# A change to a kernel

A Trainium2 kernel in raw Bass. Each change is traced through the code before it is run; then its result is given, and at the end why.

## The inputs

From the reference program:

~~~python
D_MODEL = 2048
BATCH = 1
SEQ = 256
DEPTH = 2
CHUNK = 64
N_A_LAYERS = DEPTH // 2
N_B_LAYERS = DEPTH - N_A_LAYERS
HG_KDIM = 128
HG_HEADS = D_MODEL // HG_KDIM
HG_VDIM = D_MODEL // HG_HEADS
HG_FDIM = HG_HEADS * HG_KDIM
HG_BLOCK = CHUNK // 4
FOX_HDIM = 128
FOX_HEADS = D_MODEL // FOX_HDIM
Q_BLOCK = 128
FORGET_BIAS_INIT = 2.0
EPS = 1e-6
DEPTH_2 = 1
RNN_WIDTH = D_MODEL
RNN_BLOCKS = 16
CONV_WIDTH = 4
RG_C = 8.0
N_HEADS = 16
HEAD_DIM = D_MODEL // N_HEADS
KV_RANK = 512
IDX_HEADS = 16
IDX_DIM = 64
TOPK_MAX = 256
PEER_HEADS = 8
PEER_KEYS = 128
PEER_EXPERTS = PEER_KEYS * PEER_KEYS
PEER_QDIM = 256
PEER_TOPK = 16
PEER_CHUNK = 128
SPLITS = (RNN_WIDTH, N_HEADS * HEAD_DIM, KV_RANK, IDX_HEADS * IDX_DIM, IDX_DIM, IDX_HEADS, D_MODEL, D_MODEL)
IN_WIDTH = sum(SPLITS)
_drawn_inputs = setup_inputs
def setup_inputs(seed=0):
    out = dict(first_inputs(seed))
    for name, value in second_inputs(seed + 1).items():
        if name != "x":
            out[name + "_2"] = value
    return out
def setup_inputs(seed=0):
    import zlib
    import numpy as np
    out = dict(_drawn_inputs(seed))
    spreads = {}
    factors = {'k_norm_w': 3.372,
     'b_q_norm_w': 3.721,
     'b_out_norm_w': 2.962,
     'rg_ba_2': 19.397,
     'rg_bx_2': 11.483,
     'kv_norm_g_2': 4.129,
     'idx_ln_g_2': 3.333,
     'idx_ln_b_2': 5.631,
     'conv_b_2': 3.027,
     'norm_ffn_g_2': 3.403}
    for name, (base, spread) in spreads.items():
        noise = np.random.default_rng([zlib.crc32(name.encode()), seed]).standard_normal(out[name].shape)
        drawn = base * np.exp(spread * noise) if base else spread * noise
        out[name] = __import__('jax').numpy.asarray(drawn.astype(out[name].dtype))
    for name, factor in factors.items():
        out[name] = (out[name] * factor).astype(out[name].dtype)
    return out
~~~

## The kernel

This version passes the check below. Parts that the changes do not touch are left out, as marked.

~~~python
from contextlib import ExitStack
import concourse.bass as bass
from concourse import mybir
ALU = mybir.AluOpType
ACT = mybir.ActivationFunctionType
AX = mybir.AxisListType
F32 = mybir.dt.float32
F32R = mybir.dt.float32r
I32 = mybir.dt.int32
U32 = mybir.dt.uint32
ds = bass.ds
P = 128
D = 2048
T = 256
KC = D // P
NT = T // P
HEADS = 16
PAIRS = HEADS // 2
G = 2 * P
W2 = 2 * T
EPS = 1e-6
HD_SCALE = float(P) ** -0.5
LEVELS = 7
SC = P + T
NEG = -1e30
TAKEN = -3.3e38
KV_RANK = 512
RC = KV_RANK // P
IDX_HEADS = 16
IDX_DIM = 64
TOPK = min(256, T // 4)
RG_C = 8.0
PEER_HEADS = 8
PEER_TOPK = 16
SLOTS_PER_TOKEN = PEER_HEADS * PEER_TOPK
BJ = 32
BLOCKS = P // BJ
TG = T // BJ
FH = KC // 2
PRM = {}
# ... lines 41 to 48 left out
NPRM = PRM["idx_b"] + 1
UNITS = {"A": 64, "OA": 16, "FG": 1, "F": 64, "OF": 16, "X": 13, "C": 64, "OC": 16, "Q": 16,
         "U0": 32, "U1": 32, "V0": 32, "U2": 32, "V1": 32, "U3": 32, "V2": 32, "V3": 32}
BASE = {}
# ... lines 53 to 56 left out
ALL_UNITS = _n
PEER_ORDER = [(_k[0], int(_k[1])) for _k in UNITS if _k[0] in "UV"]
PER_PAIR = 8
RAW = 4
NORM_AT = {"A": 0, "F": 1, "C": 2, "Q": 3}
SPLIT_AT = {"A": 0, "F": 8, "C": 24, "Q": 32}
MIX_AT = {"A": 0, "F": PAIRS, "C": 2 * PAIRS}
def past_zero(value):
    return not isinstance(value, int) or value > 0
def unit(i, c, per_unit, more):
    return i * (PER_PAIR * per_unit) + (c * per_unit + more)
def program(nc, x_fm, prm_h, f_bias_h, w_in_a, w_out_a, w_fgate, w_kv, w_in_b, w_out_b, w_latent, w_ikey, w_iquery, w_in_c,
            rg_wa, rg_wx, w_uk, w_uv, w_out_c, w_q, keys1, keys2, peer_u, peer_v, out):
    ctx = ExitStack()
    with ctx:
        def sb_in(stack, name, shape, dt=F32):
            return stack.enter_context(nc.sbuf_tensor(name, shape, dt))
        def sem(name):
            return ctx.enter_context(nc.semaphore(name))
        def sb(name, shape, dt=F32):
            return sb_in(ctx, name, shape, dt)
# ... lines 78 to 99 left out
        B = [ctx.enter_context(nc.psum_tensor(f"bank{b}", [P, 512], F32)) for b in range(8)]
        w_loaded = [sem(f"w_loaded{s}") for s in range(RAW)]
        hi_ready = sem("hi_ready")
        lo_ready = sem("lo_ready")
        mm_done = sem("mm_done")
# ... lines 105 to 124 left out
        def per_stage(stage, names):
            return {n: sem(f"{stage}_{n}") for n in names.split()}
# ... lines 127 to 136 left out
        sQ = per_stage("Q", "keys_in kt_done kt_ready qp_ready sc_done sc_ready sub_ready gexp_ready routed rt_done "
                            "ghi_ready slots_ready z_read pairs_ready g_done g_read gated ah_ready al_ready x_added "
                            "zsq_ready zss_done zrs_ready y_ready stored")
        m = ExitStack()
# ... lines 141 to 143 left out
        QL = [sb_in(m, f"QL{n}", [P, W2]) for n in range(LEVELS + 1)]
        KL = [sb_in(m, f"KL{n}", [P, W2]) for n in range(LEVELS + 1)]
        TL = [sb_in(m, f"TL{n}", [P, W2 >> n]) for n in range(LEVELS)]
        lmask = sb_in(m, "lmask", [P, LEVELS, P // 2])
        AT = sb_in(m, "AT", [P, 2 * NT, P])
# ... lines 149 to 177 left out
        probT_f = sb_in(m, "probT_f", [P, 2, SC])
        fz = [(prob_f if n < 3 else probT_f)[0:HEADS, :, :].rearrange("p a b -> p (a b)")[:, (n % 3) * T:(n % 3 + 1) * T]
              for n in range(5)]
        nmax_f = sb_in(m, "nmax_f", [P, 4])
# ... lines 182 to 261 left out
        def col(name, j):
            return prm[:, ds(j + PRM[name], 1)] if not isinstance(j, int) else prm[:, PRM[name] + j:PRM[name] + j + 1]
        def chunk(t, j, n=1):
            return t[:, ds(j, n), :].rearrange("p k t -> p (k t)")
        def halves(t, h):
            return t.rearrange("p (b two r) -> p b two r", two=2, r=h)
        def over(t, n):
            return t.unsqueeze(2).broadcast_to([P, t.shape[1], n])
        block = ctx.enter_context(nc.Block())
        @block.sync
        def _(eng):
            def load(i, c, src):
                if past_zero(unit(i, c, 2, 2 - 2 * RAW)):
                    eng.wait_ge(lo_ready, unit(i, c, 2, 2 - 2 * RAW))
                    eng.sem_inc(sp_passed, 1)
                eng.dma_start(raw[:, c % RAW, :], src).then_inc(w_loaded[c % RAW], 16)
            def one(w, n):
                return w[ds(n, 1)].rearrange("o p n -> p (o n)")
            def pairs(stage, sources, more=None):
                def body(i):
                    for r, (w, at) in enumerate(sources):
                        for j in range(2):
                            load(i, BASE[stage] + 2 * r + j, one(w, i * 2 + (at + j)))
                        if r == 1 and more is not None:
                            more(i)
                body(0)
                with eng.Fori(1, PAIRS) as i:
                    body(i)
            def row(stage, w, n, first=0):
                for c in range(n):
                    load(0, BASE[stage] + first + c, one(w, c))
# ... lines 293 to 304 left out
            def small(i):
                if past_zero(i * 2):
                    eng.wait_ge(sC["kv_done"], i * 2)
                    eng.sem_inc(sp_passed, 1)
                else:
                    eng.wait_ge(sX["relu_used"], IDX_HEADS)
                for j in range(2):
                    eng.dma_start(uk[:, j], w_uk[ds(i * 2 + j, 1)].rearrange("h (c p) d -> p (h c) d", p=P)).then_inc(sC["small_in"], 16)
                    eng.dma_start(uv[:, :, j], w_uv[ds(i * 2 + j, 1)].rearrange("h (c p) d -> p (h c) d", p=P)).then_inc(sC["small_in"], 16)
                for dst, src in ((wa, rg_wa), (wx, rg_wx)):
                    eng.dma_start(dst[:, :, :], src[ds(i * 2, 2)].rearrange("n c d -> c n d")).then_inc(sC["small_in"], 16)
# ... lines 316 to 321 left out
            def block_of(name, table, b):
                with eng.Fori(0, BJ // PER_PAIR) as i:
                    for c in range(PER_PAIR):
                        load(i, BASE[f"{name}{b}"] + c, one(table, i * PER_PAIR + (b * BJ + c)))
            for name, b in PEER_ORDER:
                block_of(name, peer_u if name == "U" else peer_v, b)
            for c in range(FH):
                eng.wait_ge(sQ["y_ready"], c + 1)
# ... lines 330 to 332 left out
        def _(eng):
# ... lines 334 to 358 left out
            def low_part(i, c):
                for half in range(2):
                    k = slice(half * KC // 2, (half + 1) * KC // 2)
                    eng.wait_ge(hi_ready, i * (2 * RAW) + (2 * c + half + 1))
                    eng.tensor_tensor(wl[c % 2][:, k, :], raw[:, c % RAW, :].rearrange("p (k n) -> p k n", k=KC)[:, k, :],
                                      wh[c % 2][:, k, :].bitcast(F32), ALU.subtract).then_inc(lo_ready, 1)
            with eng.Fori(0, ALL_UNITS // RAW) as i:
                for c in range(RAW):
                    low_part(i, c)
# ... lines 368 to 370 left out
        def _(eng):
            def product(i, c, out, high, low, fresh=None):
                h_, l_ = wh[c % 2], wl[c % 2]
                for half in range(2):
                    eng.wait_ge(lo_ready, unit(i, c, 2, half + 1))
                    for k in range(half * KC // 2, (half + 1) * KC // 2):
                        if fresh is not None and k % 2 == 0:
                            eng.wait_ge(fresh[0], fresh[1] + k // 2 + 1)
                        eng.matmul(out, h_[:, k, :], high[:, k, :], start=(k == 0), stop=False)
                        eng.matmul(out, h_[:, k, :], low[:, k, :], start=False, stop=False)
                        last = eng.matmul(out, l_[:, k, :], high[:, k, :], start=False, stop=(k == KC - 1))
                    last.then_inc(mm_done, 1)
            def project(stage, s, i, high, low, fresh=None):
                for j in range(2):
                    product(i, BASE[stage] + 2 * s + j, B[s][:, j * T:(j + 1) * T], high, low, fresh if j == 0 else None)
            def product_tok(i, c, out, high, low, n=P, fresh=None):
                h_, l_ = wh[c % 2], wl[c % 2]
                for half in range(2):
                    eng.wait_ge(lo_ready, unit(i, c, 2, half + 1))
                    for k in range(half * KC // 2, (half + 1) * KC // 2):
                        if fresh is not None and k % 2 == 0:
                            eng.wait_ge(fresh[0], fresh[1] + k // 2 + 1)
                        for t in range(NT):
                            tt = slice(t * P, (t + 1) * P)
                            eng.matmul(out[t], high[:, k, tt], h_[:, k, 0:n], start=(k == 0 and t == 0), stop=False,
                                       skip_group_check=True)
                            eng.matmul(out[t], high[:, k, tt], l_[:, k, 0:n], start=False, stop=False, skip_group_check=True)
# ... lines 398 to 400 left out
            def project_tok(stage, s, i, high, low):
                for j in range(2):
                    product_tok(i, BASE[stage] + 2 * s + j, [B[s][:, t * G + j * P:t * G + (j + 1) * P] for t in range(NT)],
                                high, low)
            def norm_sum(name, g):
                eng.wait_ge(sq_ready, 8 * NORM_AT[name] + g + 1)
                for c in range(2):
                    last = eng.matmul(B[4][:, 0:T], ones[:, :], sq[:, g % 2, c * T:(c + 1) * T],
                                      start=(g == 0 and c == 0), stop=(g == KC // 2 - 1 and c == 1))
                last.then_inc(ss_done, 1)
            def out_projection(stage, mixer, name):
                for g in range(KC // 2):
                    if g >= 4:
                        eng.wait_ge(x_ready, 8 * (NORM_AT[name] - 1) + g - 3)
                    for j in range(2):
                        product(0, BASE[stage] + 2 * g + j, B[g % 4][:, j * T:(j + 1) * T], hh, hl,
                                (ol_ready, MIX_AT[mixer]) if g == 0 and j == 0 else None)
                    if g >= 1:
                        norm_sum(name, g - 1)
                norm_sum(name, KC // 2 - 1)
            def pair_loop(body):
                body(0, True)
                with eng.Fori(1, PAIRS) as i:
                    body(i, False)
            def head_sum(bank, src, done):
                eng.matmul(B[bank][:, :], ones[:, :], src[:, :], start=True, stop=True).then_inc(done, 1)
            def transpose_probs(prob, done):
                for j in range(2):
                    for a in range(3):
                        last = eng.transpose(B[6 + j][:, a * P:(a + 1) * P], prob[:, j, a * P:(a + 1) * P], ident[:, :])
                    last.then_inc(done, 1)
            def weigh_values(bank, v, probT, done):
                for j in range(2):
                    c = slice(j * P, (j + 1) * P)
                    o = j * T
                    eng.matmul(B[bank][:, o:o + P], v[:, 0, c], probT[:, j, 0:P], start=True, stop=True)
                    eng.matmul(B[bank][:, o + P:o + T], v[:, 0, c], probT[:, j, P:2 * P], start=True, stop=False)
                    last = eng.matmul(B[bank][:, o + P:o + T], v[:, 1, c], probT[:, j, 2 * P:3 * P], start=False, stop=True)
                last.then_inc(done, 1)
# ... lines 440 to 443 left out
            def a_values(i):
                eng.wait_ge(s["at_ready"], i + 1)
                eng.wait_ge(s["v_ready"], i + 1)
                for j in range(2):
                    c = slice(j * P, (j + 1) * P)
                    eng.matmul(B[4][:, j * T:j * T + P], v_a[:, 0, c], AT[:, 2 * j, :], start=True, stop=True)
                    eng.matmul(B[4][:, j * T + P:(j + 1) * T], v_a[:, 0, c], AToff[:, j, :], start=True, stop=False)
                    last = eng.matmul(B[4][:, j * T + P:(j + 1) * T], v_a[:, 1, c], AT[:, 2 * j + 1, :], start=False, stop=True)
                last.then_inc(s["o_done"], 1)
            def a_norm(i):
                eng.wait_ge(s["osq_ready"], i + 1)
                head_sum(5, osq_a, s["oss_done"])
            def a_levels(i):
# ... lines 457 to 464 left out
                for l in range(LEVELS):
                    h = 1 << l
                    bank, at = (B[5 + l // 2], (l % 2) * T) if l < 6 else (B[3], 0)
                    if l == 6:
                        eng.wait_ge(s["gate_read"], i + 1)
# ... lines 470 to 476 left out
            def a_body(i, first):
                if past_zero(i):
                    eng.wait_ge(s["fz_read"], i)
                project("A", 0, i, hh, hl, (hl_ready, SPLIT_AT["A"]) if first else None)
                if not first:
                    a_values(i - 1)
# ... lines 483 to 505 left out
            def f_transpose(i):
                eng.wait_ge(s["p_ready"], i + 1)
                transpose_probs(prob_f, s["pt_done"])
            def f_values(i):
                eng.wait_ge(s["pt_ready"], i + 1)
                eng.wait_ge(s["v_ready"], i + 1)
                weigh_values(5, v_f, probT_f, s["o_done"])
            def f_norm(i):
                eng.wait_ge(s["osq_ready"], i + 1)
                head_sum(6, osq_f, s["oss_done"])
            def f_body(i, first):
# ... lines 517 to 521 left out
                if past_zero(i):
                    eng.wait_ge(s["qn_ready"], i)
                project("F", 1, i, hh, hl, (hl_ready, SPLIT_AT["F"] + 8) if first else None)
                eng.wait_ge(s["ksq_ready"], i + 1)
                if past_zero(i):
# ... lines 527 to 562 left out
            for c in range(RC):
                product(0, u + c, B[c // 2][:, (c % 2) * T:(c % 2 + 1) * T], hh, hl, (hl_ready, SPLIT_AT["C"]) if c == 0 else None)
            product_tok(0, u + RC, [B[2][:, t * (IDX_DIM + IDX_HEADS):(t + 1) * (IDX_DIM + IDX_HEADS)] for t in range(NT)],
                        hh, hl, IDX_DIM + IDX_HEADS)
# ... lines 567 to 583 left out
            for g in range(4):
                bank = 3 if g % 2 == 0 else 0
                if g == 1:
                    eng.wait_ge(s["ckv_read"], 1)
# ... lines 588 to 604 left out
            def c_transpose(i):
                eng.wait_ge(s["p_ready"], i + 1)
                transpose_probs(prob_c, s["pt_done"])
            def c_values(i):
                eng.wait_ge(s["pt_ready"], i + 1)
                eng.wait_ge(s["v_ready"], i + 1)
                weigh_values(6, v_c, probT_c, s["o_done"])
            def c_body(i, first):
                if past_zero(i):
                    eng.wait_ge(s["xr_read"], i)
                project("C", 0, i, hh, hl)
                if not first:
                    c_transpose(i - 1)
                if past_zero(i):
                    eng.wait_ge(s["q_ready"], i)
                project("C", 1, i, hh, hl)
                eng.wait_ge(s["small_in"], (i + 1) * 96)
                eng.wait_ge(s["xc_ready"], i + 1)
                if past_zero(i):
                    eng.wait_ge(s["kT_ready"], i)
                    eng.wait_ge(s["v_ready"], i)
                for n, w in enumerate((wa, wx)):
                    for j in range(2):
                        last = eng.matmul(B[4 + n][:, j * T:(j + 1) * T], w[:, j, :], xc[:, j, :], start=True, stop=True)
                last.then_inc(s["rg_done"], 1)
                if not first:
                    c_values(i - 1)
                if past_zero(i):
                    eng.wait_ge(s["mix_ready"], i)
                project("C", 2, i, hh, hl)
                eng.wait_ge(s["ri_read"], i + 1)
                for j in range(2):
                    for c in range(RC):
                        last = eng.matmul(B[4][:, j * T:(j + 1) * T], uk[:, j, c, :], ckvT[:, c, :],
                                          start=(c == 0), stop=(c == RC - 1))
                last.then_inc(s["kv_done"], 1)
                for t in range(NT):
                    for c in range(RC):
                        last = eng.matmul(B[5][:, t * G:(t + 1) * G], ckvT[:, c, t * P:(t + 1) * P],
                                          uv[:, c].rearrange("p h d -> p (h d)"), start=(c == 0), stop=(c == RC - 1))
                last.then_inc(s["kv_done"], 1)
                if past_zero(i):
                    eng.wait_ge(s["asig_ready"], i)
                project("C", 3, i, hh, hl)
                eng.wait_ge(s["kT_ready"], i + 1)
                eng.wait_ge(s["q_ready"], i + 1)
                if past_zero(i):
                    eng.wait_ge(s["o_read"], i)
                for j in range(2):
                    for t in range(NT):
                        n = (t + 1) * P
                        last = eng.matmul(B[6 + j][:, t * P:t * P + n], qT_c[:, j, t * P:(t + 1) * P], kT_c[:, j, 0:n],
                                          start=True, stop=True)
                    last.then_inc(s["s_done"], 1)
            pair_loop(c_body)
            c_transpose(PAIRS - 1)
            c_values(PAIRS - 1)
            out_projection("OC", "C", "Q")
            s = sQ
            eng.wait_ge(s["keys_in"], 32)
            for n in range(2):
                last = eng.transpose(B[6][:, n * P:(n + 1) * P], keys[:, n, :], ident[:, :])
            last.then_inc(s["kt_done"], 1)
            def key_scores(g):
                eng.wait_ge(s["qp_ready"], g + 1)
                if g == 0:
                    eng.wait_ge(s["kt_ready"], 1)
                if past_zero(g - 1):
                    eng.wait_ge(s["sc_ready"], g - 1)
                for t in range(NT):
                    for n in range(2):
                        last = eng.matmul(B[4 + g % 2][:, (2 * t + n) * P:(2 * t + n + 1) * P],
                                          qp[:, g % 2, n, t * P:(t + 1) * P], keysT[:, n, :], start=True, stop=True)
                last.then_inc(s["sc_done"], 1)
            for g in range(PEER_HEADS):
                if past_zero(g - 3):
                    eng.wait_ge(s["qp_ready"], g - 3)
                for j in range(2):
                    product(0, BASE["Q"] + 2 * g + j, B[g % 4][:, j * T:(j + 1) * T], hh, hl,
                            (hl_ready, SPLIT_AT["Q"]) if g == 0 and j == 0 else None)
                if g >= 1:
                    key_scores(g - 1)
            key_scores(PEER_HEADS - 1)
            def spread(b, i, c):
                n = i * PER_PAIR + (b * BJ + c)
                eng.wait_ge(s["pairs_ready"], n + 1)
                if past_zero(n - 1):
                    eng.wait_ge(s["g_read"], n - 1)
                for t in range(TG):
                    last = eng.matmul(B[6 + c % 2][:, t * 2 * BJ:(t + 1) * 2 * BJ], hot_a[c % 2][:, t, :],
                                      gates_b[c % 2][:, t].rearrange("p n b -> p (n b)"), start=True, stop=True)
                last.then_inc(s["g_done"], 1)
            def dots(b, i, c):
                n = i * PER_PAIR + (b * BJ + c)
                if past_zero(n - 1):
                    eng.wait_ge(s["z_read"], n - 1)
                product(i, BASE[f"U{b}"] + c, B[4 + c % 2][:, 0:T], hh, hl)
            def u_block(b):
                def body(i):
                    for c in range(PER_PAIR):
                        if b == 0 and c < 2 and isinstance(i, int):
                            eng.wait_ge(s["sc_ready"], PEER_HEADS - 1 + c)
                        dots(b, i, c)
                        if b >= 1:
                            spread(b - 1, i, c)
                body(0)
                with eng.Fori(1, BJ // PER_PAIR) as i:
                    body(i)
            def v_block(b):
                with eng.Fori(0, 2) as f:
                    for c in range(BJ // 2):
                        k0_ = BASE[f"V{b}"] + c
                        eng.wait_ge(s["al_ready"], f * (BJ // 2) + (b * BJ + c + 1))
                        for j in range(2):
                            eng.wait_ge(lo_ready, unit(f * 2, k0_, 2, j + 1))
                            for k in range(FH):
                                if c == 0 and j == 0 and k % 2 == 0 and b >= 1:
                                    eng.wait_ge(s["x_added"], f * 4 + (8 * b - 4 + k // 2 + 1))
                                o = B[k // 2][:, (k % 2) * T:(k % 2 + 1) * T]
                                h_, l_ = wh[k0_ % 2][:, j * FH + k, :], wl[k0_ % 2][:, j * FH + k, :]
                                final = c == BJ // 2 - 1 and j == 1
                                eng.matmul(o, h_, ah[c % 2][:, j, :], start=(c == 0 and j == 0 and k % 2 == 0), stop=False,
                                           skip_group_check=True)
                                eng.matmul(o, h_, al[c % 2][:, j, :], start=False, stop=False, skip_group_check=True)
                                last = eng.matmul(o, l_, ah[c % 2][:, j, :], start=False, stop=final, skip_group_check=True)
                            last.then_inc(mm_done, 1)
                        if b == BLOCKS - 2:
                            spread(BLOCKS - 1, f * 2, c)
            u_block(0)
            eng.wait_ge(s["routed"], 1)
            for t in range(NT):
                for n in range(2):
                    eng.transpose(B[6 + t][:, n * P:(n + 1) * P], place[:, t, n, :], ident[:, :])
                last = eng.transpose(B[6 + t][:, 2 * P:3 * P], tops[:, t].rearrange("p h k -> p (h k)"), ident[:, :])
            last.then_inc(s["rt_done"], 1)
            eng.wait_ge(s["slots_ready"], 1)
            u_block(1)
            v_block(0)
            u_block(2)
            v_block(1)
            u_block(3)
            v_block(2)
            v_block(3)
            for g in range(FH):
                eng.wait_ge(s["zsq_ready"], g + 1)
                for c in range(2):
                    last = eng.matmul(B[4][:, 0:T], ones[:, :], zsq[:, g % 2, c * T:(c + 1) * T],
                                      start=(g == 0 and c == 0), stop=(g == FH - 1 and c == 1))
                last.then_inc(s["zss_done"], 1)
        @block.scalar
        def _(eng):
            def rsqrt(out, src, scale):
                eng.activation(out, src, ACT.Ln, bias=eps[0:out.shape[0], 0:1], scale=scale)
                eng.drain()
                return eng.activation(out, out, ACT.Exp, scale=-0.5)
            def high_part(i, c):
                eng.wait_ge(w_loaded[c % RAW], i * (PER_PAIR // RAW * 16) + (c // RAW + 1) * 16)
                for half in range(2):
                    k = slice(half * KC // 2, (half + 1) * KC // 2)
                    if past_zero(unit(i, c, 2, half - 3)):
                        eng.wait_ge(mm_done, unit(i, c, 2, half - 3))
                    eng.activation(wh[c % 2][:, k, :], raw[:, c % RAW, :].rearrange("p (k n) -> p k n", k=KC)[:, k, :],
                                   ACT.Copy).then_inc(hi_ready, 1)
            def square_chunks(name, g):
                n = 8 * NORM_AT[name]
                if name != "A":
                    eng.wait_ge(x_ready, n - 8 + g + 1)
                if past_zero(g - 1):
                    eng.wait_ge(ss_done, n + g - 1)
                eng.activation(sq[:, g % 2, :], chunk(xT, 2 * g, 2), ACT.Square).then_inc(sq_ready, 1)
            def stream_norm(name, outs):
                eng.wait_ge(ss_done, 8 * (NORM_AT[name] + 1))
                rsqrt(rstd[:, :], B[4][:, 0:T], 1.0 / D).then_inc(rstd_ready, 1)
                for n, dst in enumerate(outs):
                    for g in range(KC // 2):
                        eng.wait_ge(hf_ready, SPLIT_AT[name] + 8 * n + g + 1)
                        eng.activation(chunk(dst, 2 * g, 2), chunk(oT, 2 * g, 2), ACT.Copy).then_inc(hh_ready, 1)
            def outputs_high(name, first, count):
                eng.wait_ge(mm_done, 2 * (BASE[name] + 64))
                for c in range(first, first + count):
                    eng.wait_ge(mixed, MIX_AT[name] + c + 1)
                    eng.activation(chunk(hh, 2 * c, 2), chunk(oT, 2 * c, 2), ACT.Copy).then_inc(oh_ready, 1)
            def after(stage, i, c):
                return unit(i, BASE[stage] + c, 2, 2)
            def out_stage(stage, name):
                for g in range(KC // 2):
                    high_part(0, BASE[stage] + 2 * g + 2)
                    high_part(0, BASE[stage] + 2 * g + 3)
                    square_chunks(name, g)
            def pair_loop(body):
                body(0, True)
                with eng.Fori(1, PAIRS) as i:
                    body(i, False)
            eng.wait_ge(consts_ready, 1)
            eng.wait_ge(x_in, 64)
            for g in range(KC // 2):
                square_chunks("A", g)
            eng.wait_ge(lb_e_ready, 1)
            eng.activation(sp[:, 1, :], sp[:, 0, :], ACT.Exp).then_inc(lb_e_ready, 1)
            eng.wait_ge(lam_e_ready, 1)
            eng.activation(sp[:, 5, :], sp[:, 4, :], ACT.Exp, scale=-1.0).then_inc(lam_e_ready, 1)
            eng.wait_ge(lam_w_ready, 1)
            eng.activation(sp[:, 7, :], sp[:, 6, :], ACT.Ln).then_inc(lam_l_ready, 1)
            high_part(0, 0)
            high_part(0, 1)
            stream_norm("A", [hh])
            s = sA
            def a_body(i, first):
                high_part(i, 2)
                eng.wait_ge(mm_done, after("A", i, 1))
                if past_zero(i):
                    eng.wait_ge(s["f_ready"], i)
                eng.activation(f0[:, :], B[0][:, :], ACT.Sigmoid)
                eng.activation(k0[:, :], B[0][:, :], ACT.Sigmoid, scale=-1.0).then_inc(s["fz_read"], 1)
                high_part(i, 3)
                if not first:
                    eng.wait_ge(s["o_done"], i)
                    eng.activation(osq_a[:, :], B[4][:, :], ACT.Square).then_inc(s["osq_ready"], 1)
                high_part(i, 4)
                eng.wait_ge(mm_done, after("A", i, 3))
                if past_zero(i):
                    eng.wait_ge(s["lv_done"], i)
                eng.activation(q_a[:, :], B[1][:, :], ACT.Copy).then_inc(s["qz_ready"], 1)
                high_part(i, 5)
                if not first:
                    a_rstd(i - 1)
                high_part(i, 6)
                eng.wait_ge(mm_done, after("A", i, 5))
                if past_zero(i):
# ... lines 834 to 842 left out
            def a_rstd(i):
                eng.wait_ge(s["oss_done"], i + 1)
                if past_zero(i):
                    eng.wait_ge(s["o_read"], i)
                rsqrt(ors_a[:, :], B[5][:, :], 1.0 / P).then_inc(s["ors_ready"], 1)
# ... lines 848 to 863 left out
            def softmax_exp(s, i, prob, nmax, rsum):
                eng.wait_ge(s["nmax_ready"], i + 1)
                for j in range(2):
                    for t in range(NT):
                        p = prob[:, j, t * P:t * P + (t + 1) * P]
                        last = eng.activation(p, p, ACT.Exp, bias=nmax[:, 2 * j + t:2 * j + t + 1],
                                              accum_out=rsum[:, 2 * j + t:2 * j + t + 1])
                last.then_inc(s["e_done"], 1)
            def copy_probs(s, i, probT):
                if past_zero(i):
                    eng.wait_ge(s["o_done"], i)
                for j in range(2):
                    eng.wait_ge(s["pt_done"], i * 2 + j + 1)
                    last = eng.activation(probT[:, j, :], B[6 + j][:, 0:SC], ACT.Copy)
                last.then_inc(s["pt_ready"], 1)
            def f_square_out(i):
                eng.wait_ge(s["o_done"], i + 1)
                eng.activation(osq_f[:, :], B[5][:, :], ACT.Square).then_inc(s["osq_ready"], 1)
            def f_rstd_out(i):
                eng.wait_ge(s["oss_done"], i + 1)
                if past_zero(i):
                    eng.wait_ge(s["o_read"], i)
                rsqrt(ors_f[:, :], B[6][:, :], 1.0 / P).then_inc(s["ors_ready"], 1)
# ... lines 887 to 950 left out
            def index_relu(g):
                for q in range(4):
                    n = 4 * g + q
                    eng.wait_ge(s["rel_done"], n + 1)
                    if past_zero(n - 3):
                        eng.wait_ge(s["relu_used"], n - 3)
                    eng.activation(relu[:, n % 4, :], B[6 + n % 2][:, 0:SC], ACT.Relu).then_inc(s["relu_ready"], 1)
            for g in range(4):
                high_part(0, u + RC + 1 + 2 * g + 2)
                high_part(0, u + RC + 1 + 2 * g + 3)
                eng.wait_ge(mm_done, 2 * (u + RC + 1 + 2 * g + 2))
                eng.activation(qi[:, g % 2, :], B[3 if g % 2 == 0 else 0][:, :], ACT.Copy,
                               scale=float(IDX_DIM) ** -0.5).then_inc(s["qi_ready"], 1)
                if g >= 1:
# ... lines 965 to 1019 left out
            def evacuate(g):
                high_part(0, BASE["Q"] + 2 * g + 2)
                high_part(0, BASE["Q"] + 2 * g + 3)
                eng.wait_ge(mm_done, 2 * (BASE["Q"] + 2 * g + 2))
                if past_zero(g - 1):
                    eng.wait_ge(s["sc_done"], g - 1)
                eng.activation(qp[:, g % 2, :, :].rearrange("p n t -> p (n t)"), B[g % 4][:, :], ACT.Copy).then_inc(s["qp_ready"], 1)
            def keep_scores(g):
                eng.wait_ge(s["sc_done"], g + 1)
                eng.activation(S12[:, :, g, :], B[4 + g % 2][:, :].rearrange("p (t n) -> p t n", t=NT), ACT.Copy).then_inc(s["sc_ready"], 1)
# ... lines 1030 to 1034 left out
            def gate_exp(tile):
                eng.wait_ge(s["sub_ready"], tile + 1)
                t_ = tops[:, tile].rearrange("p h k -> p (h k)")
                eng.activation(t_, t_, ACT.Exp).then_inc(s["gexp_ready"], 1)
            def gelus(b, i):
                for c in range(PER_PAIR):
                    high_part(i, BASE[f"U{b}"] + c + 2)
                    eng.wait_ge(mm_done, unit(i, BASE[f"U{b}"] + c, 2, 2))
                    eng.activation(acts[b % 2][:, 0, ds(i * PER_PAIR + c, 1), :].rearrange("p o t -> p (o t)"),
                                   B[4 + c % 2][:, 0:T], ACT.Gelu).then_inc(s["z_read"], 1)
            def act_high(b, f, c):
                eng.wait_ge(mm_done, unit(f * 2, BASE[f"V{b}"] + c, 2, -2))
                eng.activation(ah[c % 2][:, :, :], acts[b % 2][:, 0, 2 * c:2 * c + 2, :], ACT.Copy).then_inc(s["ah_ready"], 1)
            def v_highs(b):
                eng.wait_ge(s["gated"], (b + 1) * BJ)
                def half(f, highs):
                    act_high(b, f, 0)
                    act_high(b, f, 1)
                    for c in range(BJ // 2):
                        if c < highs:
                            high_part(f * 2, BASE[f"V{b}"] + c + 2)
                        if c < BJ // 2 - 2:
                            act_high(b, f, c + 2)
                if b < BLOCKS - 1:
                    with eng.Fori(0, 2) as f:
                        half(f, BJ // 2)
                else:
                    half(0, BJ // 2)
                    half(1, BJ // 2 - 2)
            with eng.Fori(0, 3) as i:
                gelus(0, i)
            gate_exp(0)
# ... lines 1067 to 1072 left out
            for name, b in PEER_ORDER[1:]:
                if name == "U":
                    with eng.Fori(0, BJ // PER_PAIR) as i:
                        gelus(b, i)
                else:
                    v_highs(b)
            for g in range(FH):
                eng.wait_ge(s["x_added"], 8 * BLOCKS - 8 + g + 1)
                if past_zero(g - 1):
                    eng.wait_ge(s["zss_done"], g - 1)
# ... lines 1083 to 1086 left out
        def _(eng):
# ... lines 1088 to 1101 left out
            def outputs_low(name, first, count):
                for c in range(first, first + count):
                    eng.wait_ge(oh_ready, MIX_AT[name] + c + 1)
                    eng.tensor_tensor(chunk(hl, 2 * c, 2), chunk(oT, 2 * c, 2), chunk(hh, 2 * c, 2).bitcast(F32),
                                      ALU.subtract).then_inc(ol_ready, 1)
            def add_to_stream(stage, name):
                for g in range(KC // 2):
                    eng.wait_ge(mm_done, 2 * (BASE[stage] + 2 * g + 2))
                    eng.tensor_tensor(chunk(xT, 2 * g, 2), B[g % 4][:, :], chunk(xT, 2 * g, 2), ALU.add).then_inc(x_ready, 1)
            def pair_loop(body):
                body(0, True)
                with eng.Fori(1, PAIRS) as i:
                    body(i, False)
            eng.wait_ge(params_in, 16)
# ... lines 1116 to 1156 left out
            def decays(i):
# ... lines 1158 to 1168 left out
                for l in range(LEVELS):
# ... lines 1170 to 1177 left out
                    if l < LEVELS - 1:
                        eng.tensor_tensor(TL[l + 1][:, :], seg[:, :, 0], seg[:, :, 1], ALU.mult)
                        eng.drain()
                    else:
                        last.then_inc(s["f_ready"], 1)
            def gated_out(s, i, bank, ors, on, gate, weight, name):
                eng.wait_ge(s["ors_ready"], i + 1)
                eng.tensor_tensor(on[:, :], B[bank][:, :], ors[:, :], ALU.mult).then_inc(s["o_read"], 1)
                eng.drain()
                for j in range(2):
                    a = slice(j * T, (j + 1) * T)
                    last = eng.scalar_tensor_tensor(out=chunk(oT, i * 2 + j), in0=on[:, a], scalar=col(weight, i * 2 + j),
                                                    in1=gate[:, a], op0=ALU.mult, op1=ALU.mult)
                last.then_inc(mixed, 1)
                eng.drain()
            def a_masks(i):
# ... lines 1194 to 1199 left out
                for l in range(LEVELS):
                    h, nb = 1 << l, P >> (l + 1)
                    bank, at = (B[5 + l // 2], (l % 2) * T) if l < 6 else (B[3], 0)
                    dst = AT[:, :, :].rearrange("p n (b two r) -> p n b two r", two=2, r=h)[:, :, :, 1, :]
                    mask = lmask[:, l, :].bitcast(U32).rearrange("p (b r) -> p b r", r=h)
# ... lines 1205 to 1210 left out
            def a_body(i, first):
                decays(i)
                if not first:
                    gated_out(s, i - 1, 4, ors_a, on_a, gate_a, "a_onorm", "A")
                eng.wait_ge(s["sig_ready"], i + 1)
                eng.tensor_tensor(gate_a[:, :], B[3][:, :], sig_a[:, :], ALU.mult).then_inc(s["gate_read"], 1)
                a_masks(i)
# ... lines 1218 to 1322 left out
            eng.drain()
            with eng.Fori(0, TOPK // 8) as _:
                for t in range(NT):
                    eng.max(top8[:, t, :], iscore[:, t * P:t * P + (t + 1) * P])
# ... lines 1327 to 1336 left out
            def c_tail(i):
                eng.wait_ge(s["o_done"], i + 1)
                eng.wait_ge(s["asig_ready"], i + 1)
                eng.tensor_tensor(on_c[:, :], B[6][:, :], asig[:, :], ALU.mult).then_inc(s["o_read"], 1)
                eng.drain()
                eng.tensor_tensor(chunk(oT, i * 2, 2), on_c[:, :], mixr[:, :], ALU.add).then_inc(mixed, 1)
# ... lines 1343 to 1393 left out
                eng.drain()
                for n in range(len(src)):
                    eng.max(vals[n][:, 8:16], scratch[n])
                eng.drain()
                for n in range(len(src)):
                    eng.max_index(inds[n][:, 8:16], vals[n][:, 8:16], scratch[n])
                eng.drain()
            def route(h):
                eng.wait_ge(s["sc_ready"], h + 1)
                for n in range(4):
                    eng.tensor_copy(work[n][:, :], S12[:, n // 2, ds(h, 1), (n % 2) * P:(n % 2 + 1) * P].rearrange("p o k -> p (o k)"))
                eng.drain()
                top16([vtop[:, n, :] for n in range(4)], [itop[:, n, :] for n in range(4)], [w[:, :] for w in work],
                      [w[:, :] for w in rest])
                k = [P, PEER_TOPK, PEER_TOPK]
                eng.tensor_copy(itopf[:, :, :], itop[:, :, :])
                for t in range(NT):
                    eng.tensor_tensor(cand[:, t].rearrange("p (a b) -> p a b", a=PEER_TOPK), vtop[:, 2 * t, :].unsqueeze(2).broadcast_to(k),
                                      vtop[:, 2 * t + 1, :].unsqueeze(1).broadcast_to(k), ALU.add)
                eng.drain()
                top16([ctop[:, t, :] for t in range(NT)], [cpos[:, t, :] for t in range(NT)], [cand[:, t, :] for t in range(NT)], cand2)
                eng.tensor_scalar(cab[:, :, 0, :], cpos[:, :, :], 4, None, ALU.logical_shift_right)
                eng.tensor_scalar(cab[:, :, 1, :], cpos[:, :, :], PEER_TOPK - 1, None, ALU.bitwise_and)
                eng.drain()
                eng.tensor_copy(cabf[:, :, :, :], cab[:, :, :, :])
                eng.drain()
                for n in range(4):
                    eng.tensor_tensor(onehot[:, n], cabf[:, n // 2, n % 2, :].unsqueeze(2).broadcast_to(k),
                                      iota[:, 0:PEER_TOPK].unsqueeze(1).broadcast_to(k), ALU.is_equal)
                eng.drain()
                for n in range(4):
                    eng.tensor_tensor(onehot[:, n], onehot[:, n], itopf[:, n, :].unsqueeze(1).broadcast_to(k), ALU.mult)
                eng.drain()
                eng.tensor_reduce(epart[:, :, :], onehot[:, :], AX.X, ALU.add)
                eng.drain()
                for n in range(4):
                    eng.tensor_copy(place[:, n // 2, n % 2, ds(h * PEER_TOPK, PEER_TOPK)], epart[:, n, :])
                eng.tensor_copy(tops[:, :, ds(h, 1), :].rearrange("p t o k -> p t (o k)"), ctop[:, :, :])
                eng.drain()
            def gates(tile):
                k = [P, PEER_HEADS, PEER_TOPK]
                t_ = tops[:, tile]
                eng.tensor_copy(gsum[:, 0, :], t_[:, :, 0])
                eng.drain()
                eng.tensor_tensor(t_, t_, gsum[:, 0, :].unsqueeze(2).broadcast_to(k), ALU.subtract).then_inc(s["sub_ready"], 1)
                eng.wait_ge(s["gexp_ready"], tile + 1)
                eng.tensor_reduce(gsum[:, 0, :], t_, AX.X, ALU.add)
                eng.drain()
                eng.reciprocal(gsum[:, 1, :], gsum[:, 0, :])
                eng.drain()
                eng.tensor_tensor(t_, t_, gsum[:, 1, :].unsqueeze(2).broadcast_to(k), ALU.mult)
                eng.drain()
            def hot_rows(b, i, c):
                n = i * PER_PAIR + (b * BJ + c)
                if past_zero(n - 1):
                    eng.wait_ge(s["g_done"], n - 1)
                tt = ds(i * (PER_PAIR * TG) + c * TG, TG)
                ka, kb = [P, TG, P], [P, TG, BJ]
                eng.tensor_tensor(hot_b[:, :, :], slotT[:, 1, tt].unsqueeze(2).broadcast_to(kb),
                                  iota[:, b * BJ:(b + 1) * BJ].unsqueeze(1).broadcast_to(kb), ALU.is_equal)
                eng.tensor_tensor(hot_a[c % 2][:, :, :], slotT[:, 0, tt].unsqueeze(2).broadcast_to(ka),
                                  iota[:, :].unsqueeze(1).broadcast_to(ka), ALU.is_equal)
            def gate_rows(b, i, c):
                tt = ds(i * (PER_PAIR * TG) + c * TG, TG)
                k = [P, TG, 2, BJ]
                eng.tensor_tensor(gates_b[c % 2][:, :, :, :], hot_b[:, :, :].unsqueeze(2).broadcast_to(k),
                                  gT[:, tt, :].bitcast(F32).unsqueeze(3).broadcast_to(k), ALU.mult).then_inc(s["pairs_ready"], 1)
            def gate(b, i, c, after=None):
                n = i * PER_PAIR + (b * BJ + c)
                eng.wait_ge(s["g_done"], n + 1)
                two = B[6 + c % 2][:, :].rearrange("p (t n b) -> p t n b", n=2, b=BJ)
                eng.tensor_copy(gsums[:, :, :], two[:, :, 0, :])
                if after is not None:
                    hot_rows(*after)
                eng.drain()
                eng.tensor_tensor(gsums[:, :, :], two[:, :, 1, :], gsums[:, :, :], ALU.add).then_inc(s["g_read"], 1)
                if after is not None:
                    gate_rows(*after)
                eng.drain()
                part = acts[b % 2][:, 0, :, ds(i * (PER_PAIR * TG) + c * TG, TG)]
                eng.tensor_tensor(part, gsums[:, :, :].rearrange("p t b -> p b t"), part, ALU.mult).then_inc(s["gated"], 1)
                eng.drain()
            def gate_turns(b):
                eng.wait_ge(s["z_read"], (b + 1) * BJ)
                last_turn = BJ // PER_PAIR - 1
                with eng.Fori(0, last_turn) as i:
                    for c in range(PER_PAIR):
                        gate(b, i, c, (b, i, c + 2))
                for c in range(PER_PAIR):
                    gate(b, last_turn, c, (b, last_turn, c + 2) if c < PER_PAIR - 2 else (b + 1, 0, c + 2 - PER_PAIR))
            def act_low(b, f, c):
                eng.wait_ge(s["ah_ready"], f * (BJ // 2) + (b * BJ + c + 1))
                eng.tensor_tensor(al[c % 2][:, :, :], acts[b % 2][:, 0, 2 * c:2 * c + 2, :], ah[c % 2][:, :, :].bitcast(F32),
                                  ALU.subtract).then_inc(s["al_ready"], 1)
            def add_experts(b, f):
                eng.wait_ge(mm_done, unit(f * 2, BASE[f"V{b}"] + BJ // 2 - 1, 2, 2))
                for n in range(4):
                    c_ = chunk(xT, f * FH + 2 * n, 2)
                    eng.tensor_tensor(c_, B[n][:, :], c_, ALU.add).then_inc(s["x_added"], 1)
            def v_turns(b):
                with eng.Fori(0, 2) as f:
                    for c in range(BJ // 2):
                        act_low(b, f, c)
                    add_experts(b, f)
            with eng.Fori(0, PEER_HEADS) as h:
                route(h)
            for t in range(NT):
                gates(t)
            eng.drain().then_inc(s["routed"], 1)
            eng.wait_ge(s["ghi_ready"], 1)
            for t in range(NT):
                tt = slice(t * P, (t + 1) * P)
                eng.tensor_copy(slotT[:, :, tt], B[6 + t][:, 0:2 * P].rearrange("p (n k) -> p n k", n=2))
                eng.tensor_tensor(gT[:, tt, 1], B[6 + t][:, 2 * P:3 * P], gT[:, tt, 0].bitcast(F32), ALU.subtract)
            eng.drain().then_inc(s["slots_ready"], 1)
            for c in range(2):
                hot_rows(0, 0, c)
                eng.drain()
                gate_rows(0, 0, c)
                eng.drain()
            gate_turns(0)
            v_turns(0)
            gate_turns(1)
            v_turns(1)
            gate_turns(2)
            b = BLOCKS - 2
            eng.wait_ge(s["z_read"], BLOCKS * BJ)
            for f in range(2):
                for c in range(BJ // 2):
                    act_low(b, f, c)
                    n = f * (BJ // 2) + c
                    gate(b + 1, 0, n, (b + 1, 0, n + 2) if n + 2 < BJ else None)
                add_experts(b, f)
            v_turns(3)
            eng.wait_ge(s["zrs_ready"], 1)
            for g in range(FH):
                for c in (2 * g, 2 * g + 1):
                    last = eng.scalar_tensor_tensor(out=y[:, c, :], in0=xT[:, c, :], scalar=col("fin", c), in1=rstd[:, :],
                                                    op0=ALU.mult, op1=ALU.mult)
                last.then_inc(s["y_ready"], 1)
def kernel(**inputs):
    import numpy as np
    import concourse.bacc as bacc
    from concourse.bass_utils import run_bass_kernel_spmd
    a = {k: np.asarray(v) for k, v in inputs.items()}
    def units(w):
        n = -(-w.shape[1] // P)
        w = np.pad(w, ((0, 0), (0, n * P - w.shape[1])))
        return w.reshape(KC, P, n, P).transpose(2, 1, 0, 3).reshape(n, P, KC * P)
    def wide(v):
        return np.reshape(v, (KC, P)).T
    pack = [wide(a[n][0]) for n in ("a_norm_w", "a_lb_logits", "a_out_norm_w")]
    pack += [wide(a["kv_norm_w"]), wide(a["b_norm_w"][0]), wide(a["b_out_norm_w"][0]), wide(a["norm_mix_g_2"][0])]
    pack += [wide(a["conv_w_2"][0, n]) for n in range(4)]
    pack += [wide(a[n][0]) for n in ("conv_b_2", "rg_ba_2", "rg_bx_2", "rg_lambda_2", "norm_ffn_g_2")] + [wide(a["norm_final_g_2"])]
    pack += [a["k_norm_w"].reshape(P, 1), a["b_q_norm_w"].reshape(P, 1), a["kv_norm_g_2"].reshape(RC, P).T]
    pack += [np.concatenate([a[n][0], a[n][0]]).reshape(P, 1) for n in ("idx_ln_g_2", "idx_ln_b_2")]
    w_c = a["w_in_2"][0]
    i_q = 2 * D + KV_RANK
    i_k = i_q + IDX_HEADS * IDX_DIM
    i_g = i_k + IDX_DIM + IDX_HEADS
    arrays = {
        "x_fm": a["x"][0].T.reshape(KC, P, T).transpose(1, 0, 2),
        "prm_h": np.concatenate(pack, axis=1),
        "f_bias_h": a["kv_f_bias"].reshape(HEADS, 1),
        "w_in_a": units(a["a_w_in"][0]), "w_out_a": units(a["a_w_out"][0]),
        "w_fgate": units(a["kv_w"][:, 2 * D:]), "w_kv": units(a["kv_w"][:, 0:2 * D]),
        "w_in_b": units(a["b_w_in"][0]), "w_out_b": units(a["b_w_out"][0]),
        "w_latent": units(w_c[:, 2 * D:i_q]), "w_ikey": units(w_c[:, i_k:i_g]), "w_iquery": units(w_c[:, i_q:i_k]),
        "w_in_c": np.concatenate([units(w_c[:, c:c + D]) for c in (0, D, i_g, i_g + D)]),
        "rg_wa": a["rg_wa_2"][0], "rg_wx": a["rg_wx_2"][0],
        "w_uk": a["w_uk_2"][0], "w_uv": a["w_uv_2"][0], "w_out_c": units(a["w_o_2"][0]), "w_q": units(a["peer_wq_2"][0]),
        "keys1": a["peer_keys1_2"][0], "keys2": a["peer_keys2_2"][0],
        "peer_u": a["peer_u_2"][0].reshape(P, P, KC, P).transpose(1, 3, 2, 0).reshape(P, P, KC * P),
        "peer_v": a["peer_v_2"][0].reshape(P, BLOCKS, BJ // 2, 2, 2, D // 2).transpose(1, 4, 2, 0, 3, 5).reshape(P, P, D),
    }
    arrays = {k: np.ascontiguousarray(v) for k, v in arrays.items()}
    nc = bacc.Bacc("TRN2", target_bir_lowering=False, num_devices=1)
    aps = {k: nc.dram_tensor(k, v.shape, F32, kind="ExternalInput").ap() for k, v in arrays.items()}
    out = nc.dram_tensor("out", (P, KC, T), F32, kind="ExternalOutput").ap()
    program(nc, out=out, **aps)
    r = run_bass_kernel_spmd(nc, [arrays], core_ids=[0])
    return r.results[0]["out"].transpose(2, 1, 0).reshape(1, T, D)
~~~

## The check

Each version is built for the chip and then run in the instruction-level simulator with its race detector on. The run must end, and the outputs must be finite and agree with the reference within bounds. A version can fail by a data race, a semaphore race, a deadlock, NaN or inf, wrong values, a read of memory that it has not written, or a refusal by the build. The simulator fills memory that was never written with NaN and refuses most reads of bytes that still belong to an earlier tile.

## Change 1, to the kernel above

~~~diff
--- before.py
+++ after.py
@@ -1491,10 +1491,17 @@
                     c_ = chunk(xT, f * FH + 2 * n, 2)
                     eng.tensor_tensor(c_, B[n][:, :], c_, ALU.add).then_inc(s["x_added"], 1)
             def v_turns(b):
-                with eng.Fori(0, 2) as f:
-                    for c in range(BJ // 2):
-                        act_low(b, f, c)
-                    add_experts(b, f)
+                gating = b == BLOCKS - 2
+                if gating:
+                    eng.wait_ge(s["z_read"], BLOCKS * BJ)
+                act_low(b, 0, 0)
+                for n in range(BJ):
+                    if n + 1 < BJ:
+                        act_low(b, (n + 1) // (BJ // 2), (n + 1) % (BJ // 2))
+                    if gating:
+                        gate(b + 1, 0, n, (b + 1, 0, n + 2) if n + 2 < BJ else None)
+                    if n % (BJ // 2) == BJ // 2 - 1:
+                        add_experts(b, n // (BJ // 2))
             with eng.Fori(0, PEER_HEADS) as h:
                 route(h)
             for t in range(NT):
@@ -1516,14 +1523,7 @@
             gate_turns(1)
             v_turns(1)
             gate_turns(2)
-            b = BLOCKS - 2
-            eng.wait_ge(s["z_read"], BLOCKS * BJ)
-            for f in range(2):
-                for c in range(BJ // 2):
-                    act_low(b, f, c)
-                    n = f * (BJ // 2) + c
-                    gate(b + 1, 0, n, (b + 1, 0, n + 2) if n + 2 < BJ else None)
-                add_experts(b, f)
+            v_turns(2)
             v_turns(3)
             eng.wait_ge(s["zrs_ready"], 1)
             for g in range(FH):
~~~

### Trace

1. Hunks in order.
   - Hunk 1 rewrites `v_turns(b)`. The `Fori` over f with `act_low` then `add_experts` becomes an unrolled loop over n = 0..31. `act_low` runs one trip ahead, `gate(b + 1, ...)` is folded in for b == 2, and `add_experts` follows trips 15 and 31. It touches al[0..1], ah[0..1], acts, banks B[0..3] and B[6..7], xT, and the semaphores ah_ready, al_ready, x_added, mm_done, z_read, g_done, g_read, pairs_ready and gated.
   - Hunk 2 replaces the inline block for b = 2 with `v_turns(2)`. The removed `eng.wait_ge(s["z_read"], BLOCKS * BJ)` reappears inside `v_turns`.

2. Indices of the new loop. `act_low(b, 0, 0)` comes first, then trip n issues `act_low` for turn n+1: trip 0 gives (0,1), trip 14 gives (0,15), trip 15 gives (1,0), trip 30 gives (1,15), and trip 31 none. That is 32 calls in turn order, so al_ready still rises once per turn to b*32+32. `f` is now a Python int. `f * (BJ // 2)`, `unit(f * 2, ...)` and `chunk(xT, f * FH + 2 * n, 2)` all take ints. Names and shapes hold.

3. Does running ahead overwrite al while the tensor engine reads it? `act_low` of turn n+1 writes al[(n+1)%2], last read by turn n-1. It waits ah_ready b*32+n+2. The matching `act_high` waits `unit(f * 2, BASE[...] + c, 2, -2)`, which for turn m = n+1 is 2*BASE+2m-2 = 2*(BASE+n), meaning units through turn n-1 are done. Turn 0 and turn 16 follow the same arithmetic, and 16 is even so the slot parity continues. The ah wait closes this one.

4. Does act_low ahead of the gate deadlock for b = 2? Trip 15 first needs ah_ready for turn 16. On the scalar queue, `act_high(b, 1, 0)` follows `high_part` of V+17, whose second half waits mm_done 2*BASE+32 (34 + 1 - 3), so turn 15 must be complete.
   - Turn 15 needs al_ready of turn 15, issued at trip 14, and the tensor engine must have passed `spread(3, 0, 14)`.
   - That spread waits for pairs_ready of pair 14, produced in `gate` of 12, and for g_read through 12, also from `gate` of 12. Both precede trip 15 on the vector queue.
   - `gate` of 15 then waits for spread 15, which needs pair 15 and g_read from `gate` of 13. Available.
   - Turn 16 then waits x_added 17..20, supplied by `add_experts(2, 0)` after `gate` of 15. No cycle at the middle.
   - At trip 31, `gate` of 31 needs spread 31, which needs `gate` of 29. No cycle at the end.

5. Does the folded gate clash with act_low? For b = 2, act_low reads acts[0] and gate writes acts[1], since (b+1)%2 = 1. The z_read wait of 128 precedes both, as in the removed block. Nothing found.

6. Now the order that the move changes: `act_low(b, 1, 0)` formerly followed `add_experts(b, 0)` on the vector queue, and at trip 15 it now precedes it. Which waits on the tensor engine guard banks B[0..3] at the start of the second half? In `v_block`, the bank wait is
   `if c == 0 and j == 0 and k % 2 == 0 and b >= 1:` `eng.wait_ge(s["x_added"], f * 4 + (8 * b - 4 + k // 2 + 1))`.
   - For b = 1, f = 0: values 5..8, the adds of `add_experts(0, 1)`. For b = 1, f = 1: 9..12, the adds of `add_experts(1, 0)`. Guarded. b = 2 and 3 scale likewise.
   - For b = 0 the condition is false for both f. At f = 0 no earlier expert sum sits in the banks. At f = 1 the sum of the first half does.

7. Is anything else holding b = 0, f = 1, c = 0 back? Its waits are `al_ready` >= 16+1 = 17 and lo_ready for unit V0+16.
   - al_ready 17 was formerly raised by an `act_low` that stood behind all four adds of `add_experts(0, 0)`, so this wait ordered the bank reads before the bank writes. Now it is raised by the `act_low` at trip 15, before any of those adds is issued.
   - lo_ready for that unit comes from gpsimd following `high_part` of V+16, whose mm_done waits are 2*BASE+29 and +30 (turn 14). This contains nothing from x_added.
   - Unit V+17, likewise, waits only on turn 15.
   - `spread` inside `v_block` runs only for b == 2, so it adds no wait here.
   Hence no printed edge runs from `add_experts(0, 0)` to the first matmuls of f = 1.

8. Follow the values. Turn 15 ends with mm_done = 2*(BASE+16). The scalar engine finishes high_part V+17 and raises ah_ready 17. The vector engine runs `act_low(0, 1, 0)` and raises al_ready to 17. From that moment two engines are free: the vector engine starts
   `eng.tensor_tensor(c_, B[n][:, :], c_, ALU.add)` on B[0], then B[1], B[2], B[3]; its mm_done wait is already met.
   The tensor engine, with al_ready 17, issues `eng.matmul(o, h_, ah[c % 2][:, j, :], start=(c == 0 and j == 0 and k % 2 == 0), ...)` into B[0] for k = 0, 1, B[1] for k = 2, 3, and so on.
   These are a read and a write of the same bank on all 128 partitions, unordered. The Trainium skill's PSUM page says the hardware neither arbitrates nor stalls such a meeting: two engines on one bank and quadrant collide and the reader may get wrong data. The `start` write would also replace the first half's sum before it reaches xT.

9. Could queue order save it? The two accesses are on different engines, so no queue orders them, and the only shared semaphore, al_ready, is now raised before the read. At the end of b = 0, `act_low(1, 0, 0)` comes after `add_experts(0, 1)`, and x_added 5..8 also guards there. The fault is confined to the middle of block 0.

10. Weighing. Deadlock was tested at trips 15 and 31 and closes. al slots, z_read, and acts close. Left-out lines (such as 1067 to 1072 and 398 to 400) do not decide this, since every wait in the `v_block` loop is printed. The missing order on B[0..3] at b = 0, f = 1 holds on every schedule, so the forecast is that the race detector stops the run at the tensor engine's write against the vector engine's read of those banks. Wrong sums in xT would be a consequence met later.

Verdict before the run: it fails with a data race (chance of passing: 4 in 100).

### Result

The version failed with a data race.

~~~text
PsumBankConflict: PSUM bank conflict (core 0): PE WRITE(bank0) and the earlier DVE READ(bank0) both use PSUM bank 0, partitions 0-31, and nothing orders them: the earlier instruction is DVE instruction #1930 and engine PE is only synchronized with DVE instructions through #1929.
Prior Instruction I-21536 : DVE TensorTensor wait:S[mm_done]>=700 out=[dt.float32@xT_set:[[4096, 128], [1, 512]]] in=[dt.float32@bank0_set:[[512, 128], [1, 512]], dt.float32@xT_set:[[4096, 128], [1, 512]]] op=AluOpType.add  update:S[Q_x_added]++1
Current Instruction I-10968 :  PE Matmult wait:S[lo_ready]>=R[PE_tmp_10965] out=[dt.float32@bank0_set:[[512, 128], [1, 256]]] in=[dt.float32r@ah0_set:[[512, 128], [1, 256]], dt.float32r@wh0_set:[[2048, 128], [1, 128]]] start_tensor_calc=True stop_tensor_calc=False tile_size=(128, 128) tile_position=(0, 0) 
~~~

## Trying a fix

Steps 6 to 8 found this. DVE #1930, waiting for mm_done>=700 = 2 * (334 + 16), is the first add of `add_experts(0, 0)`. PE's bank0 `start` matmul, synchronized only through #1929, needs the bank wait that `v_block` gives only to b >= 1.

~~~diff
--- before.py
+++ after.py
@@ -719,6 +719,6 @@
                             eng.wait_ge(lo_ready, unit(f * 2, k0_, 2, j + 1))
                             for k in range(FH):
-                                if c == 0 and j == 0 and k % 2 == 0 and b >= 1:
-                                    eng.wait_ge(s["x_added"], f * 4 + (8 * b - 4 + k // 2 + 1))
+                                if c == 0 and j == 0 and k % 2 == 0:
+                                    eng.wait_ge(s["x_added"], f * 4 + (8 * b - 4 + k // 2 + 1) if b >= 1 else f * (k // 2 + 1))
                                 o = B[k // 2][:, (k % 2) * T:(k % 2 + 1) * T]
                                 h_, l_ = wh[k0_ % 2][:, j * FH + k, :], wl[k0_ % 2][:, j * FH + k, :]
~~~

For b = 0 the four counts are 0 at f = 0 and 1 to 4 at f = 1, so each bank's add precedes its overwrite. Of the tensor engine's turns the adds need none past turn 15, also through the `act_low` ahead of them on the vector queue, so no cycle arises. Later increments follow the counted ones on the vector queue. At f = 0 each is a register-held wait for zero, as `a_rstd(i - 1)` already has in the first trip of its `Fori`; negative counts are avoided. The run-ahead in `v_turns` stays whole, and a hidden second fault looks unlikely. Chance of passing: 88 in 100.

The patched version passed the check.

The pass confirms that the missing waits were the fault and that the checker accepts a register-held wait for zero; the patched version was not run on a chip. The patch cures it: each first overwrite of a bank follows that bank's add, and `v_turns` keeps its run-ahead. It gives up only the unsafe overlap, besides four empty waits at f = 0. The 334 rests on left-out lines that fill `BASE`.

## Why change 1 failed

The rule, from the Trainium skill's PSUM page and the check, is that two engines must not meet in one bank and quadrant. Before the change, `al_ready` ordered the add before the overwrite, because `act_low` stood behind `add_experts` on the vector queue. By that page a chip would risk a collision error and wrong reads, or a sum overwritten by the `start` matmul.

The trace in hindsight. The trace's forecast was right. Step 7 decided it, and step 6 found the `b >= 1` gap.

Step 9 is false in "the only shared semaphore, al_ready": the add also waits on `mm_done`, which the tensor engine raises. The true fact is narrower: `al_ready` is the only printed semaphore raised by the vector queue that the start of b = 0, f = 1 waits on.

Step 7's "comes from gpsimd" rests on a left-out decorator; the printed `low_part` waits only on `hi_ready`. Its "waits only on turn 15" is false as written: `high_part` also waits on `w_loaded`, which the loads on the sync queue raise. Those loads wait only on `lo_ready`, so nothing from `x_added` comes in and the conclusion stands.

The patched version still runs `act_low` ahead and folds in `gate`, so its pass supports the closings of steps 3 to 5 in the simulator.

To carry over. When a producer is moved ahead of a PSUM access on its own queue, list which waits elsewhere relied on that producer's semaphore to cover the access, and check the explicit bank guard for the first block, where a condition such as `b >= 1` may skip it.
